# A change to a kernel

A Trainium2 kernel in raw Bass. Each change is traced through the code before it is run; then its result is given, and at the end why.

## The inputs

From the reference program:

~~~python
D_MODEL = 1024
BATCH = 1
SEQ = 1024
DEPTH = 1
D_MIX = D_MODEL
D_A = D_MIX // 2
D_B = D_MIX - D_A
CHUNK = 128
H_A = 4
HD_A = D_A // H_A
H_B = 4
HD_B = D_B // H_B
CONV_W = 31
D_FF = 4 * D_MODEL
IN_COLS = 2 * D_A + 2 * D_B
EPS = 1e-6
DEPTH_2 = 2
N_A_LAYERS = DEPTH_2 // 2
N_B_LAYERS = DEPTH_2 - N_A_LAYERS
QB = 128
DA_HEAD_DIM = 64
DA_HEADS = D_MODEL // (2 * DA_HEAD_DIM)
DA_QK = DA_HEADS * 2 * DA_HEAD_DIM
DA_V = DA_HEADS * 2 * DA_HEAD_DIM
DA_IN = 2 * DA_QK + DA_V + DA_V
LAMBDA_INIT = tuple(0.8 - 0.6 * math.exp(-0.3 * l) for l in range(N_A_LAYERS))
SB_HEAD_DIM = 64
SB_HEADS = D_MODEL // SB_HEAD_DIM
SB_W = SB_HEADS * SB_HEAD_DIM
SB_IN = SB_W + SB_W
ROPE_THETA = 500000.0
ROT_DIM = DA_HEAD_DIM // 4
RMS_EPS = 1e-6
_drawn_inputs = setup_inputs
def setup_inputs(seed=0):
    out = dict(first_inputs(seed))
    for name, value in second_inputs(seed + 1).items():
        if name != "x":
            out[name + "_2"] = value
    return out
def setup_inputs(seed=0):
    import zlib
    import numpy as np
    out = dict(_drawn_inputs(seed))
    spreads = {}
    factors = {'sgu_ln_g': 3.856,
     'sgu_ln_b': 8.0,
     'conv_ln_b': 4.939,
     'a_norm_2': 4.021,
     'a_q_norm_2': 8.0,
     'a_k_norm_2': 8.0,
     'a_lq1_2': 7.542,
     'a_lk1_2': 5.4,
     'a_lk2_2': 4.772,
     'a_subln_2': 6.245,
     'kv_norm_2': 7.005,
     'b_norm_2': 7.102}
    for name, (base, spread) in spreads.items():
        noise = np.random.default_rng([zlib.crc32(name.encode()), seed]).standard_normal(out[name].shape)
        drawn = base * np.exp(spread * noise) if base else spread * noise
        out[name] = __import__('jax').numpy.asarray(drawn.astype(out[name].dtype))
    for name, factor in factors.items():
        out[name] = (out[name] * factor).astype(out[name].dtype)
    return out
~~~

## The kernel

This version passes the check below. Parts that the changes do not touch are left out, as marked.

~~~python
import math
from contextlib import ExitStack
import concourse.bass as bass
from concourse import mybir
F32 = mybir.dt.float32
F16 = mybir.dt.float16
BF16 = mybir.dt.bfloat16
I32 = mybir.dt.int32
ALU = mybir.AluOpType
ACT = mybir.ActivationFunctionType
AX = mybir.AxisListType
P = 128
S = 1024
D = 1024
NT = S // P
# ... lines 16 to 31 left out
    def up(self, *key, by=1):
        self.n += by
        self.value[key] = self.n
        return self.sem, by
    def at(self, *key):
        return self.sem, self.value.get(key, 1)
    def last(self):
        return self.sem, self.n
class Nothing:
    def then_inc(self, sem, by):
        return self
class Program:
    def __init__(self, engine=None):
        self.engine, self.passed = engine, {}
    def wait_ge(self, sem, value):
        if sem and self.passed.get(sem.name, 0) < value:
            self.passed[sem.name] = value
            if self.engine:
                self.engine.wait_ge(sem, value)
# ... lines 51 to 62 left out
    def tensor_copy(self, *a):
        return self.engine.tensor_copy(*a) if self.engine else Nothing()
    def tensor_tensor(self, *a):
        return self.engine.tensor_tensor(*a) if self.engine else Nothing()
    def tensor_scalar(self, *a):
        return self.engine.tensor_scalar(*a) if self.engine else Nothing()
    def scalar_tensor_tensor(self, out, in0, scalar, in1, op0, op1):
        if not self.engine:
            return Nothing()
        return self.engine.scalar_tensor_tensor(out=out, in0=in0, scalar=scalar, in1=in1, op0=op0, op1=op1)
# ... lines 73 to 78 left out
    def reciprocal(self, *a):
        return self.engine.reciprocal(*a) if self.engine else Nothing()
# ... lines 81 to 89 left out
        self.turn, self.place, self.held, self.before, self.emptied = 0, {}, {}, {}, {}
# ... lines 91 to 101 left out
    def ap(self, key):
        return self.aps[self.place.get(key, 0)]
    def empty(self, keys, signal, *mark):
        up = signal.up(*mark)
        for key in keys:
            self.emptied[key] = signal.last()
        return up
# ... lines 109 to 138 left out
def block_kernel(nc, A):
    ctx = ExitStack()
    with ctx:
# ... lines 142 to 144 left out
        def sig(name):
            if name not in signals:
                signals[name] = Signal(ctx.enter_context(nc.semaphore("s_" + name)))
            return signals[name]
# ... lines 149 to 153 left out
        WS = RG[:, 8192:16384]
        ident = sb("ident", [P, P])
        ones = sb("ones", [P, P])
        OV = sb("OV", [P, 2304])
# ... lines 158 to 172 left out
        lamt = sb("lamt", [P, 8])
# ... lines 174 to 180 left out
        oss = sb("oss", [P, 16])
# ... lines 182 to 184 left out
        banks = Banks(PS)
# ... lines 186 to 190 left out
        def col(i, n=1):
            return scl[:, i:i + n]
# ... lines 193 to 279 left out
        AT = [OV[:, 0:1024], WS[:, 7168:8192]]
        def ea(u):
            return RG[:, 512 * u:512 * u + 512] if u < 4 else EA[u % 4]
        def e2(u):
            return RG[:, 2048 + 512 * u:2560 + 512 * u] if u < 3 else E2[u % 3]
        X3 = view_kt(R3)
        K2 = R1[:, :].bitcast(F16).rearrange("p (s k n) -> p s k n", s=2, k=8)
        V2 = view_kt(R2)
        Q2 = R3[:, 0:8192].bitcast(F16).rearrange("p (s k n) -> p s k n", s=2, k=8)
        EB = [WS[:, 1024 * i:1024 * i + 1024] for i in range(4)]
        EC = [WS[:, 4096 + 1024 * i:5120 + 1024 * i] for i in range(3)]
        AT2 = [OV[:, 1024 * i:1024 * i + 1024] for i in range(2)]
        def kept(u):
            return EB[2 + u] if u < 2 else EC[u % 3]
        XB3 = view_kt(R1)
        OUT = [R3[:, 1024 * i:1024 * i + 1024] for i in range(8)]
        turned_taps = 16
        taps_order = ([(0, w) for w in range(1, 11)]
                      + [(m, w) for w in range(1, TAPS - 10) for m, w in ((0, w + 10), (1, w))]
                      + [(m, w) for w in range(1, 11) for m, w in ((1, w + 20), (2, w))]
                      + [(2, w) for w in range(11, TAPS)] + [(3, w) for w in range(turned_taps + 1, TAPS)])
        ao_order = [(c, n, mi) for c in range(2) for n in range(2) for mi in range(4)]
        out_order = [(n, c, mi) for n in range(2) for c in range(2) for mi in range(4)]
        half_first = [(mi, n) for n in range(2) for mi in range(4)]
        tile_first = [(mi, n) for mi in range(4) for n in range(2)]
        q_units = [(c, t) for c in range(2) for t in range(4)] + [(c, t) for c in range(2) for t in range(4, 8)]
        qk_units = [(0, c, t) for c, t in q_units] + [(1, c, t) for c in range(2) for t in range(NT)]
        da_groups = [(i, range(h, h + n)) for i in range(NT) for n in [(4, 2, 1, 1, 1, 1, 1, 1)[i]]
                     for h in range(0, 8, n)]
        da_first = sum(i < 4 for i, _ in da_groups)
        def da_bank(u, c):
            if u < da_first:
                return 2 * (u % 3) + c
            return 2 * ((da_first + 2 * (u - da_first) + c) % 3)
        def da_width(u):
            i, hs = da_groups[u]
            return len(hs) * 128 * (i + 1)
        def da_scores(u, c):
            b = da_bank(u, c)
# ... lines 319 to 324 stand in the diff
                     for n in [(8, 4, 2, 2, 1, 1, 1, 1)[i]] for h in range(0, 16, n)]
        sb_last = {i: max(u for u, (j, _) in enumerate(sb_groups) if j == i) for i in range(NT)}
        sb_pieces = range(22, 30)
        def piece(a, u):
            at = 512 * (u - sb_pieces[0])
            return a[:, at:at + 512]
        def sb_pitch(i):
            return (128, 256, 512, 512)[i] if i < 4 else 1024
        def sb_scores(u):
            i, hs = sb_groups[u]
            z = PS[:, 1024 * (u % 3):1024 * (u % 3) + len(hs) * sb_pitch(i)]
            return z.rearrange("p (h k) -> p h k", h=len(hs))[:, :, 0:width(i)]
        def by_head(buffer, u):
            i, hs = sb_groups[u]
            return buffer[:, 0:len(hs) * width(i)].rearrange("p (h k) -> p h k", h=len(hs))
        def halves(n):
            return [(s, 512 * s, min(512, n - 512 * s)) for s in range((n + 511) // 512)]
        def sb_halves(u):
            i, hs = sb_groups[u]
            return halves(len(hs) * width(i))
        def width(i):
            return 128 * (i + 1)
        def down_order(c, n):
            return [("down", c, mi, n) for mi in range(8)]
        ff_middle = {c: down_order(c - 2, 0) + down_order(c - 2, 1) for c in range(2, 8)}
        ff_end = [down_order(6, 0), down_order(7, 0), down_order(6, 1) + down_order(7, 1)]
        def tensor(e):
            full = sig("bank_full")
            def product_t(i, m, n, rhs, key, bank=None, ready=None, between=None):
                b = banks.take(key) if bank is None else banks.take_at(key, bank)
                e.wait_ge(*sig("weight").at(i))
                e.wait_ge(*banks.free(key))
                last = 3 if w_wide(i) else 7
                for k in range(last + 1):
                    if between and k == 4:
                        between()
# ... lines 361 to 597 left out
            def up(c):
                for z, (mi, n) in enumerate(half_first):
                    if c == 0 and z == 2:
                        spread("norm2", 1)
                    product_t(UP[c], mi, n, h_rhs, ("up", c, mi, n), ready=h_ready("norm2", n),
                              between=(lambda: sums("norm2", 1)) if (c, z) == (0, 1) else None)
# ... lines 604 to 660 left out
            def scores(u):
                i, hs = da_groups[u]
                w = width(i)
                for c in range(2):
                    for q in range(0, da_width(u), 512):
# ... lines 666 to 676 left out
                    mm = [e.matmul(z[c][:, w - 128:w], identb[:, :], maskb[:, :], start=False, stop=True,
                                   skip_group_check=True) for c in range(2)]
                for c in range(2):
                    mm[c].then_inc(*full.up("za", u, c))
            def turn_a(v, part):
                if 0 <= v < N and part < len(halves(da_width(v))):
                    s, at, n = halves(da_width(v))[part]
                    b = banks.take_at(("ta", v, s), 6)
                    e.wait_ge(*sig("joined_a").at(v))
                    e.wait_ge(*banks.free(("ta", v, s)))
                    for x in range(0, n, 128):
                        mm = e.transpose(b[:, x:x + 128], ea(v)[:, at + x:at + x + 128], ident[:, :])
                    mm.then_inc(*full.up("ta", v, s))
            N = len(da_groups)
            scores(0)
            scores(1)
            product_n(28, NT - 1, ("gg", NT - 1, 0), bank=6)
            scores(2)
            product_n(29, NT - 1, ("gg", NT - 1, 1), bank=7)
            for u in range(2, N + 3):
                if u == 2:
                    scores(3)
                if 4 <= u < N:
                    scores(u)
                turn_a(u - 2, 0)
                if u == N + 2:
                    for i in range(4):
                        finish_turn(i, 0, i)
                if u >= 3:
                    v = u - 3
                    i, hs = da_groups[v]
                    for x, h in enumerate(hs):
                        if h % 4 == 0:
                            banks.take_at(("pva", i, h // 4), 7)
                            e.wait_ge(*banks.free(("pva", i, h // 4)))
                            e.wait_ge(*sig("bank_act").at("vv", 1, NT - 1))
# ... lines 713 to 719 stand in the diff
                turn_a(u - 2, 1)
                if u == N + 2:
                    for i in range(4):
                        finish_turn(i, 1, (i + 4) % 6)
            for z, (c, n, mi) in enumerate(ao_order):
                if z in (2, 3):
                    for i in (2 * z, 2 * z + 1):
                        finish_turn(i, 0)
                        finish_turn(i, 1)
                if z == 13:
                    sums("kv_norm_2", 0)
                if z == 14:
                    spread("kv_norm_2", 0)
                if z == 4:
                    banks.turn = 0
                product_t(30 + c, mi, n, h_rhs, ("ao", c, mi, n), bank=(2, 3, 4, 5)[z] if z < 4 else None,
                          ready=lambda k: sig("bank_dve").at("ot", 4 * n + 3, 1 if n else k // 4))
            for c in range(2):
                for z, (mi, n) in enumerate(half_first if c == 0 else tile_first):
                    if c == 0 and z == 1:
                        sums("kv_norm_2", 1)
                    if c == 0 and z == 2:
                        spread("kv_norm_2", 1)
                    product_t(32 + c, mi, n, h_rhs, ("k2", c, mi, n), ready=h_ready("kv_norm_2", n))
            for t in range(NT):
                for c in range(2):
                    product_n(34 + c, t, ("v2", c, t))
                if t == 4:
                    spread("b_norm_2", 0)
            for c in range(2):
                for z, (mi, n) in enumerate(half_first if c == 0 else tile_first):
                    if c == 0 and z == 0:
                        spread("b_norm_2", 1)
                    product_t(36 + c, mi, n, h_rhs, ("q2", c, mi, n), ready=h_ready("b_norm_2", n))
            for t in range(NT - 1):
# ... lines 755 to 767 left out
            def scores(groups):
# ... lines 769 to 777 left out
                for two in range(0, len(items), 2):
                    pair = items[two:two + 2]
                    w = width(pair[0][1])
# ... lines 781 to 798 left out
            N = len(sb_groups)
# ... lines 800 to 804 left out
            for u in range(1, N + 2):
                if u == 1:
                    scores([3])
                elif 2 < u < N - 1:
# ... lines 809 to 812 left out
                for part in range(2):
                    if 1 <= u < N + 1 and part < len(sb_halves(u - 1)):
# ... lines 815 to 822 left out
                    if u >= 2:
# ... lines 824 to 827 left out
                        for x, h, j in blocks[mid:] if part else blocks[:mid]:
# ... lines 829 to 833 left out
                            at = width(i) * x + 128 * j
# ... lines 835 to 868 left out
        def vector(e):
            full, step = sig("bank_full"), sig("dve_step")
            def measure(i):
                e.wait_ge(*sig("raw1" if i == 1 else "raw").at(i))
                e.tensor_reduce(w_col(i, 0), w_raw(i), AX.X, ALU.max,
                                apply_absolute_value=True).then_inc(*sig("w_peak").up(i))
            def power(inv, f, top, bits=14, key=None):
# ... lines 876 to 882 left out
                return e.reciprocal(f, inv)
# ... lines 884 to 904 left out
            def first_factor():
# ... lines 906 to 911 left out
                e.reciprocal(w_col(0, 2), w_inv(0)).then_inc(*sig("w_factor").up(0))
# ... lines 913 to 921 left out
            def feed(i, use):
                if (i, use) in LOW:
                    convert_low(LOW[i, use])
                if (i, use) in MEASURE:
                    measure(MEASURE[i, use])
# ... lines 927 to 934 left out
            def inverse(name, n):
                e.wait_ge(*sig("root").at(name, n))
                e.reciprocal(rs[:, 4 * n:4 * n + 4], st[:, 4 * n:4 * n + 4]).then_inc(*step.up())
# ... lines 938 to 960 left out
            def residual(X, k, n, key, i, j=0):
# ... lines 962 to 964 left out
                e.scalar_tensor_tensor(x, banks.ap(key), w_scale(i, j), x, ALU.mult,
                                       ALU.add).then_inc(*banks.empty([key], sig("bank_dve"), *key))
# ... lines 967 to 982 left out
            e.reciprocal(rs[:, 0:4], st[:, 0:4]).then_inc(*step.up())
# ... lines 984 to 991 left out
            def tokens_scale():
                e.wait_ge(*sig("x_root").at(1))
                e.reciprocal(rs[:, 4:8], st[:, 4:8]).then_inc(*step.up())
# ... lines 995 to 1034 left out
            def run_taps(k):
                for m, w in taps_order[taken[0]:taken[0] + k]:
                    first = turned_taps if m == 3 else 0
                    if w == first + 1:
                        e.wait_ge(*sig("glu").at(m, 1))
                        e.tensor_scalar(MIX[:, 4 + m, :], G[:, m, first:first + S], tap(first, m), gain("conv_b", m),
                                        ALU.mult, ALU.add).then_inc(*sig("conv_dve").up(m, first))
                    e.wait_ge(*sig("conv_dve").at(m, w - 1))
                    e.scalar_tensor_tensor(MIX[:, 4 + m, :], G[:, m, w:w + S], tap(w, m), MIX[:, 4 + m, :], ALU.mult,
                                           ALU.add).then_inc(*sig("conv_dve").up(m, w))
# ... lines 1045 to 1056 left out
            for j in range(3):
# ... lines 1058 to 1061 left out
                else:
                    e.scalar_tensor_tensor(bias_parts, bias_part, ident[0:3, j:j + 1], bias_parts, ALU.mult,
                                           ALU.add).then_inc(*step.up())
# ... lines 1065 to 1073 left out
            e.tensor_tensor(col(28), col(28), col(27), ALU.add).then_inc(*step.up())
# ... lines 1075 to 1106 left out
            e.tensor_tensor_reduce(LB0[:, 128:192], LB0[:, 128:192], LB0[:, 192:256], 1.0, 0.0, ALU.mult, ALU.add,
                                   lamt[:, 0:1])
            e.tensor_tensor_reduce(LB0[:, 256:320], LB0[:, 256:320], LB0[:, 320:384], 1.0, 0.0, ALU.mult, ALU.add,
                                   lamt[:, 1:2]).then_inc(*sig("lambda_sums").up())
            def attention_gains():
                e.wait_ge(*sig("lambda_exp").at())
                e.tensor_scalar(lamt[:, 4:5], lamt[:, 3:4], -LAM0, None, ALU.add).then_inc(*step.up())
                e.wait_ge(*step.last())
                e.tensor_tensor(lamt[:, 5:6], lamt[:, 4:5], lamt[:, 2:3], ALU.subtract).then_inc(*step.up())
# ... lines 1116 to 1146 left out
            e.reciprocal(rs[:, 16:24], st[:, 16:24]).then_inc(*step.up())
            for t in range(NT):
                e.wait_ge(*sig("v_gain").at(t))
                e.wait_ge(*step.last())
                e.scalar_tensor_tensor(V[:, t, :], V[:, t, :], rs[:, 16 + t:17 + t], lnb, ALU.mult,
                                       ALU.add).then_inc(*sig("v_norm").up(t))
# ... lines 1153 to 1178 left out
            def centre_factor(mi):
                c = 24 + 8 * mi
                e.wait_ge(*sig("bank_act").at("csum", mi))
                e.reciprocal(rs[:, c:c + 8], st[:, c:c + 8]).then_inc(*step.up())
# ... lines 1183 to 1210 left out
            def out_residual(part, n, c, mi):
# ... lines 1212 to 1214 left out
                e.scalar_tensor_tensor(x, banks.ap(key), col(31 + c) if part else w_scale(4 + c), x, ALU.mult,
                                       ALU.add).then_inc(*banks.empty([key], sig("bank_dve"), *key))
# ... lines 1217 to 1265 left out
            def up(c):
                for z in range(8):
                    if c == 0 and z == 1:
                        inverse("norm2", 1)
                        diagonal(("norm2", 0), ("norm2", 1), 4)
                    if c == 0 and z in (2, 3):
                        normalize("norm2", 1, XT, lambda k: SQ2n[:, k, :], range(4 * z - 8, 4 * z - 4))
                    feed(UP[c], z + 1)
                    if z == 0:
                        h_scale(UP[c], "norm2")
                    for y in range(z + 1) if c == 0 and z == 3 else [z] if c or z > 3 else []:
                        ff_square(c, y)
                e.wait_ge(*sig("ff_square").last())
                e.tensor_reduce(col(112 + c % 2), col(96 + 8 * (c % 2), 8), AX.X,
                                ALU.max).then_inc(*sig("ff_peak").up(c))
# ... lines 1281 to 1293 left out
            def final_factors(n):
                c = 4 * n
                e.wait_ge(*sig("final_root").at(n))
                e.reciprocal(rs[:, c:c + 4], st[:, c:c + 4]).then_inc(*step.up())
# ... lines 1298 to 1303 left out
                e.reciprocal(rs[:, 8 + c:12 + c], st[:, 8 + c:12 + c]).then_inc(*step.up())
# ... lines 1305 to 1341 left out
            def qk_norm(u):
# ... lines 1343 to 1350 left out
                e.tensor_reduce(oss[:, 0:8], g3(sqb), AX.X, ALU.add).then_inc(*sig("qk_sum").up(u))
# ... lines 1352 to 1359 left out
                e.reciprocal(orr[:, 8:16], orr[:, 0:8]).then_inc(*step.up())
# ... lines 1361 to 1398 left out
            for t in range(NT):
                if t == 0:
                    h_scale(28, "a_norm_2")
                    h_scale(29, "a_norm_2")
                    measure(30)
# ... lines 1404 to 1418 left out
                e.wait_ge(*sig("o_rs").at(0))
                e.tensor_tensor(o3, o3, r3, ALU.mult).then_inc(*sig("o_gated_dve").up(i, g))
            def finish_mean(bt4):
                l1, m = l_sum(0, 4 * bt4, 0, 32), oss2[:, 32 * bt4:32 * bt4 + 32]
                e.wait_ge(*sig("exp").at(da_first - 1 if bt4 == 0 else len(da_groups) - 1, 1))
                e.tensor_tensor(l1, l1, l1, ALU.mult).then_inc(*step.up())
                e.wait_ge(*step.last())
                e.wait_ge(*sig("o_sum").at(4 * bt4 + 3, 1))
                e.scalar_tensor_tensor(m, l1, EPS * P, m, ALU.mult, ALU.add).then_inc(*sig("o_mean").up(bt4))
            def finish_root(bt4):
                e.wait_ge(*sig("o_root").at(bt4))
                if bt4:
                    e.wait_ge(*sig("o_gated_dve").at(3, 1))
                e.reciprocal(rs[:, 32:64], st[:, 32:64]).then_inc(*sig("o_rs").up(bt4))
            def finish_factor():
                e.wait_ge(*sig("o_top").at())
                e.tensor_scalar(col(124), col(124), math.sqrt(P), None, ALU.mult).then_inc(*step.up())
                e.wait_ge(*step.last())
                power(col(61), col(125), col(124)).then_inc(*sig("o_factor").up())
            def finish_low(i, g):
                key = ("ot", i, g)
                e.wait_ge(*sig("o_high").at(i, g))
                low_half(HT[:, i, g, 0, :, :], HT[:, i, g, 1, :, :],
                         banks.ap(key).rearrange("p (k q) -> p k q", k=4), col(125)).then_inc(
                    *banks.empty([key], sig("bank_dve"), *key))
            def top(u, sides):
                n, w = len(da_groups[u][1]), width(da_groups[u][0])
                c, m = sides[0], da_scale(u, sides[0])
                if len(sides) == 2:
                    b = 512 * da_bank(u, 0)
                    z = PS[:, b:b + 1024].rearrange("p (c k) -> p c k", c=2)[:, :, 0:n * w]
                    z = z.rearrange("p c (h k) -> p c h k", h=n)
                    m = mx[:, m:m + 2 * n]
                    out = m.rearrange("p (c h) -> p c h", c=2)
                else:
                    z, m = da_scores(u, c), mx[:, m:m + 1]
# ... lines 1455 to 1460 stand in the diff
                    top(u, (0, 1))
                elif u < N:
                    top(u, (0,))
                    top(u, (1,))
# ... lines 1465 to 1483 stand in the diff
                    gg = GG[:, i, cols512(g)]
                    c0 = 8 * i + 4 * g
                    e.wait_ge(*full.at("pva", i, hs[-1]))
                    e.wait_ge(*sig("gg_gain").at(i))
                    e.wait_ge(*sig("o_square").at(i, g))
                    e.tensor_tensor(gg, banks.ap(("pva", i, g)), gg, ALU.mult).then_inc(
                        *banks.empty([("pva", i, g)], sig("o_out"), i, g))
                    e.tensor_reduce(oss2[:, c0:c0 + 4], sqb.rearrange("p (h e) -> p h e", h=4), AX.X,
                                    ALU.add).then_inc(*sig("o_sum").up(i, g))
                if da_first <= u < da_first + 8:
                    j = u - da_first
                    e.wait_ge(*sig("raw").at(31))
                    e.tensor_reduce(col(112 + j), w_raw(31)[:, 512 * j:512 * j + 512], AX.X, ALU.max,
                                    apply_absolute_value=True).then_inc(*step.up())
                if u == da_first + 8:
                    e.wait_ge(*step.last())
                    e.tensor_reduce(w_col(31, 0), col(112, 8), AX.X, ALU.max).then_inc(*sig("w_peak").up(31))
                if da_first + 9 <= u < da_first + 13:
                    t, g = NT - 2 + (u - da_first - 9) // 2, (u - da_first - 9) % 2
                    e.wait_ge(*sig("gg_gain").at(t))
                    e.tensor_reduce(col(29 + u - da_first), GG[:, t, cols512(g)], AX.X, ALU.max,
                                    apply_absolute_value=True).then_inc(*step.up())
                if u == da_first + 13:
                    e.wait_ge(*step.last())
                    e.tensor_reduce(col(123), col(32, 10), AX.X, ALU.max).then_inc(*sig("o_peak").up())
                if u == da_first + 5:
                    finish_mean(0)
                if u == da_first + 16:
                    finish_factor()
                if u == da_first + 11:
                    factor(31)
                if u == N:
# ... lines 1516 to 1521 stand in the diff
            finish_root(1)
            for i in (4, 5, 6):
                finish_tile(i)
            for z, (c, n, mi) in enumerate(ao_order):
                if z in (2, 3):
                    for i in (2 * z, 2 * z + 1):
                        finish_low(i, 0)
                        finish_low(i, 1)
                if z == 4:
                    convert_low(31)
                if z == 13:
                    inverse("kv_norm_2", 0)
                    diagonal(("final_g", 1), ("kv_norm_2", 0), 0)
                if z % 8 == 0:
                    scale(30 + c, col(61))
                if z == 0:
                    e.wait_ge(*sig("x_back").at())
                residual(X3, 4 * c + mi, n, ("ao", c, mi, n), 30 + c)
                feed(30 + c, z % 8 + 1)
                if z >= 14:
                    normalize("kv_norm_2", 0, X3, lambda k: SQ2[:, k, :], range(4 * z - 56, 4 * z - 52))
            for c in range(2):
                for z, (mi, n) in enumerate(half_first if c == 0 else tile_first):
                    if c == 0 and z == 1:
                        inverse("kv_norm_2", 1)
                        diagonal(("kv_norm_2", 0), ("kv_norm_2", 1), 4)
                    if c == 0 and z in (2, 3):
                        normalize("kv_norm_2", 1, X3, lambda k: SQ2n[:, k, :], range(4 * z - 8, 4 * z - 4))
                    feed(32 + c, z + 1)
                    bank_low(("k2", c, mi, n), K2[:, 1, 4 * c + mi, cols512(n)])
                e.wait_ge(*sig("weight").at(32 + c))
                e.tensor_scalar(ksc[:, c:c + 1], w_inv(32 + c), HINV[:, 4:5], 2.0 ** 37, ALU.mult,
                                ALU.mult).then_inc(*sig("ksc").up(c))
            def b_h(n, before):
                diagonal(before, ("b_norm_2", n), 4 * n)
# ... lines 1557 to 1578 left out
            measure(40)
# ... lines 1580 to 1592 left out
            N = len(sb_groups)
# ... lines 1594 to 1603 left out
            for u in range(N + 3):
                if u != 3:
                    gated(u - 3)
                if u < N:
                    i, hs = sb_groups[u]
                    w, n = width(i), len(hs)
# ... lines 1610 to 1614 left out
                if u < N:
                    i, hs = sb_groups[u]
                    w = width(i)
# ... lines 1618 to 1638 left out
            for c in range(2):
                for t in range(NT):
# ... lines 1641 to 1649 left out
                    if (t, c) == (NT - 1, 1):
                        for x in range(2):
# ... lines 1652 to 1654 left out
                            e.scalar_tensor_tensor(h, banks.ap(key)[:, 0:256], cc, h, ALU.mult,
                                                   ALU.add).then_inc(*banks.empty([key], sig("bank_dve"), *key))
                    else:
                        e.wait_ge(*full.at("fo", t, c))
                        e.scalar_tensor_tensor(o, banks.ap(("fo", t, c)), cc, o, ALU.mult, ALU.add).then_inc(
                            *banks.empty([("fo", t, c)], sig("bank_dve"), "fo", t, c))
                    if (c, t) == (0, 1):
                        measure(41)
                    if (c, t) == (0, 3):
                        convert(41)
        def scalar(e):
            full = sig("bank_full")
            def convert(i):
# ... lines 1668 to 1671 left out
                if i == 31:
                    e.wait_ge(*full.at("pva", NT - 1, 7))
                    e.wait_ge(*sig("joined_a").at(len(da_groups) - 1))
# ... lines 1675 to 1716 left out
            e.activation(lamt[:, 6:7], epst[:, 0:1], ACT.Sqrt)
# ... lines 1718 to 1777 left out
            e.activation(lamt[:, 2:4], lamt[:, 0:2], ACT.Exp).then_inc(*sig("lambda_exp").up())
# ... lines 1779 to 1883 left out
            def up(c):
                for z in range(8):
                    if c == 0 and z == 1:
                        root("norm2", 1)
                    if c == 0 and z in (2, 3):
                        normalize("norm2", 1, lambda k: SQ2n[:, k, :], range(4 * z - 8, 4 * z - 4))
                    feed(UP[c], z + 1)
                    for y in range(z + 1) if c == 0 and z == 3 else [z] if c or z > 3 else []:
                        ff_relu(c, y)
                    if c == 0 and z == 4:
                        total(7)
# ... lines 1895 to 1938 left out
            def qk_square(u):
# ... lines 1940 to 1947 left out
                e.activation(orr[:, 0:8], oss[:, 0:8], ACT.Sqrt, bias=epst[:, 0:1], scale=1.0 / 64).then_inc(
# ... lines 1949 to 1994 left out
            e.activation(lamt[:, 7:8], epst[:, 0:1], ACT.Exp).then_inc(*sig("table").up())
# ... lines 1996 to 2005 left out
                e.activation(st[:, 32:64], oss2[:, 32 * bt4:32 * bt4 + 32], ACT.Sqrt, scale=1.0 / P).then_inc(*sig("o_root").up(bt4))
            def turned(v, part):
                if 0 <= v < N and part < len(halves(da_width(v))):
                    s, at, n = halves(da_width(v))[part]
                    e.wait_ge(*full.at("ta", v, s))
                    if v >= 2:
                        i, hs = da_groups[v - 2]
                        e.wait_ge(*full.at("pva", i, hs[-1]))
                    e.copy(AT[v % 2][:, at:at + n], banks.ap(("ta", v, s))[:, 0:n]).then_inc(
                        *banks.empty([("ta", v, s)], sig("turned_a"), v, s))
            def exp(u, c):
                i, hs = da_groups[u]
                w = width(i)
                out = ea(u) if c == 0 else e2(u)
                e.wait_ge(*sig("top_a").at(u, c) if u >= da_first else sig("top_a").at(u, 1))
                if c == 0 and u >= 4:
                    e.wait_ge(*full.at("ta", u - 4, halves(da_width(u - 4))[-1][0]))
                if c == 1 and u >= 3:
                    e.wait_ge(*sig("joined_a").at(u - 3))
                held = [("za", u, c, q) for q in range(0, da_width(u), 512)]
                if c == 0 or u >= da_first:
                    m = da_scale(u, c)
                    m = mx[:, m:m + len(hs) * (1 if u >= da_first else 2)]
                    e.wait_ge(*sig("constants").at("ssc"))
                    e.activation(m, m, ACT.Copy, scale=ssc).then_inc(*sig("top_scaled").up(u, c))
                    e.wait_ge(*sig("top_scaled").at(u, c))
                for x, h in enumerate(hs):
                    j = da_scale(u, c, x)
                    ex = e.activation(out[:, w * x:w * x + w], da_scores(u, c)[:, w * x:w * x + w], ACT.Exp,
                                      bias=mx[:, j:j + 1], scale=ssc, accum_out=l_sum(c, i, h))
                ex.then_inc(*banks.empty(held, sig("exp"), u, c))
            N = len(da_groups)
            for u in range(N + 4):
                if u == 0:
                    e.wait_ge(*sig("weight").at(30))
                if u < N:
# ... lines 2042 to 2048 stand in the diff
                    bo = banks.ap(("pva", i, g))
                    e.wait_ge(*full.at("pva", i, hs[-1]))
                    if (i, g) != (0, 0):
                        e.wait_ge(*(sig("o_sum").at(i, 0) if g else sig("o_sum").at(i - 1, 1)))
                    e.activation(sqb, bo, ACT.Square).then_inc(*sig("o_square").up(i, g))
                if u < N:
                    exp(u, 1)
                if u == 2:
                    gate_silu(NT - 1)
                    e.wait_ge(*sig("table").at())
                    e.activation(lamt[:, 7:8], epst[:, 0:1], ACT.Exp)
                    turned(0, 0)
                if u >= 2:
                    turned(u - 1, 0)
                for x in {N + 1: range(4), N + 2: range(4, 8)}.get(u, ()):
                    finish_high(x % 4, x // 4)
            finish_root(1)
            convert(31)
            for z, (c, n, mi) in enumerate(ao_order):
                if z in (2, 3):
                    for i in (2 * z, 2 * z + 1):
                        finish_high(i, 0)
                        finish_high(i, 1)
                if z == 13:
                    root("kv_norm_2", 0)
                square("kv_norm_2", n, 4 * c + mi, X3, sig("bank_dve").at("ao", c, mi, n))
                feed(30 + c, z % 8 + 1)
                if z >= 14:
                    normalize("kv_norm_2", 0, lambda k: SQ2[:, k, :], range(4 * z - 56, 4 * z - 52),
                              full.at("ao", 1, 3, 0))
            for c in range(2):
                for z, (mi, n) in enumerate(half_first if c == 0 else tile_first):
                    if c == 0 and z == 1:
                        root("kv_norm_2", 1)
                    if c == 0 and z in (2, 3):
# ... lines 2084 to 2128 left out
            def turned(v, part):
                if 0 <= v < N and part < len(sb_halves(v)):
                    s, at, n = sb_halves(v)[part]
                    e.wait_ge(*full.at("tb", v, s))
                    if v >= 2:
                        i, hs = sb_groups[v - 2]
                        e.wait_ge(*full.at("pvb", i, hs[-1]))
                    e.copy(AT2[v % 2][:, at:at + n], banks.ap(("tb", v, s))[:, 0:n]).then_inc(
                        *banks.empty([("tb", v, s)], sig("turned_b"), v, s))
# ... lines 2138 to 2141 left out
            N = len(sb_groups)
            for u in range(N + 4):
                if u < N:
# ... lines 2145 to 2152 left out
                if u == 3:
                    turned(0, 0)
                    turned(0, 1)
                    turned(1, 0)
                if u > 3:
                    turned(u - 2, 1)
                if u < N:
# ... lines 2160 to 2172 left out
                if u == 3:
                    turned(1, 1)
                if u > 2:
                    turned(u - 1, 0)
# ... lines 2177 to 2194 left out
        def gpsimd(e):
            def across(top, peak):
                return e.partition_all_reduce(top, peak, P, bass.bass_isa.ReduceOp.max)
            def measure(i):
                if i in BOUNDED:
                    return
                e.wait_ge(*sig("w_peak").at(i))
                across(w_col(i, 1), w_col(i, 0)).then_inc(*sig("w_top").up(i))
            def total(i):
                e.wait_ge(*sig("w_sum").at(i))
                across(w_col(i, 1), w_col(i, 0)).then_inc(*sig("w_top").up(i))
            def feed(i, use):
                if (i, use) in MEASURE:
                    measure(MEASURE[i, use])
            def add_square(name, n, k):
                for j in range(2 if name == "final" else 1):
# ... lines 2211 to 2213 left out
                    if k:
                        acc = squares_at(name, n, 0, j)
                        e.tensor_tensor(acc, acc, squares_at(name, n, k, j), ALU.add).then_inc(
                            *sig("square_sum_0" if j == 0 and name == "final" else "square_sum").up(name, n, k))
            e.wait_ge(*sig("gain_peak").at())
            across(scl[:, 12:18], scl[:, 6:12]).then_inc(*sig("gain_top").up("norms"))
            across(scl[:, 26:28], scl[:, 24:26]).then_inc(*sig("gain_top").up("conv"))
            e.wait_ge(*sig("w_peak").at(0))
            across(col(78, 2), col(72, 2)).then_inc(*sig("w_top").up(0))
# ... lines 2223 to 2225 left out
            across(col(90), col(86)).then_inc(*sig("gated_top").up())
# ... lines 2227 to 2231 left out
            def up(c):
                for z in range(8):
                    feed(UP[c], z + 1)
                e.wait_ge(*sig("ff_peak").at(c))
                across(col(121 + c % 2), col(112 + c % 2)).then_inc(*sig("ff_top").up(c))
# ... lines 2237 to 2245 left out
                feed(DOWN[7], j + 1)
                add_square("final", 0, j)
            for j, key in enumerate(ff_end[2]):
                feed(DOWN[key[1]], j % 8 + 9)
                if j >= 8:
                    add_square("final", 1, j - 8)
            g3 = lambda a: a.rearrange("p (g d) -> p g d", g=8)
            for u, (which, c, t) in enumerate(qk_units):
                q = qkb(u)
                e.wait_ge(*sig("qk_scaled").at(u))
                if u:
                    e.wait_ge(*sig("rotated").at(u - 1))
                cc = rope[:, t, 0:16].rearrange("p (o d) -> p o d", o=1).broadcast_to([P, 8, 16])
                ns = rope[:, t, 16:24].rearrange("p (o d) -> p o d", o=1).broadcast_to([P, 8, 8])
                sn = rope[:, t, 24:32].rearrange("p (o d) -> p o d", o=1).broadcast_to([P, 8, 8])
                r3 = lambda i: rp[:, i, :].rearrange("p (g d) -> p g d", g=8)
                e.wait_ge(*sig("rope_in").at())
                e.tensor_tensor(r3(0), g3(q)[:, :, 0:16], cc, ALU.mult)
                e.tensor_tensor(r3(1)[:, :, 0:8], g3(q)[:, :, 8:16], ns, ALU.mult)
                e.tensor_tensor(r3(1)[:, :, 8:16], g3(q)[:, :, 0:8], sn, ALU.mult).then_inc(*sig("pool_step").up())
                e.wait_ge(*sig("pool_step").last())
                e.tensor_tensor(g3(q)[:, :, 0:16], r3(0), r3(1), ALU.add).then_inc(*sig("rotated").up(u))
                feed(22 + 2 * which + c, t + 1)
            for c in range(2):
                for t in range(NT):
                    feed(26 + c, t + 1)
            e.wait_ge(*sig("constants").at("subln"))
            for t in range(NT):
                gg = GG[:, t, :].rearrange("p (h e) -> p h e", h=8)
                e.wait_ge(*sig("bank_act").at("gg", t, 1))
                e.tensor_tensor(gg, gg, subln.rearrange("p (o e) -> p o e", o=1).broadcast_to([P, 8, P]),
                                ALU.mult).then_inc(*sig("gg_gain").up(t))
            def finish_tile(i):
                r3 = rs[:, 32 + 8 * (i % 4):40 + 8 * (i % 4)].rearrange("p (h o) -> p h o", o=1).broadcast_to([P, 8, P])
                o3 = GG[:, i, :].rearrange("p (h e) -> p h e", h=8)
# ... lines 2281 to 2289 stand in the diff
                feed(30 + c, z % 8 + 1)
            for c in range(2):
                for z in range(8):
                    feed(32 + c, z + 1)
            for t in range(NT):
                for c in range(2):
                    feed(34 + c, t + 1)
            for c in range(2):
                for z in range(8):
                    feed(36 + c, z + 1)
            measure(40)
            for i in range(NT):
                e.wait_ge(*sig("g_peak").at(i))
                across(col(32 + i), col(24 + i)).then_inc(*sig("g_top").up(i))
            measure(41)
        def sync(e):
            def load(i):
                name = "raw1" if i == 1 else "raw"
                if i > 1:
                    e.wait_ge(*sig("weight").at(0 if i == 2 else i - 1))
                if i == 31:
                    e.wait_ge(*sig("bank_full").at("ta", 3, 0))
                    e.wait_ge(*sig("joined_a").at(2))
                e.dma_start(w_raw(i).rearrange("p (k n) -> p k n", k=4 if w_wide(i) else 8),
                            w_source(i)).then_inc(*sig(name).up(i, by=16))
            for t in range(NT):
                if t == 4:
                    for j in range(2):
                        e.dma_start(w_raw(0)[:, 2048 * j:2048 * j + 2048].rearrange("p (k n) -> p k n", k=4),
                                    w_source(0)[:, 4 * j:4 * j + 4, :]).then_inc(
                            *(sig("raw").up(0, 1, by=16) if j else sig("raw0").up(0, 0, by=16)))
                    e.wait_ge(*sig("x_in1").at())
                e.dma_start(X0[:, t, :], A["x"][0, 128 * t:128 * t + 128, :]).then_inc(*sig(f"x_in{t}").up(by=16))
            load(1)
            e.dma_start(cent, A["c_cent"]).then_inc(*sig("small_in").up(by=16))
# ... lines 2325 to 2337 left out
            e.wait_ge(*sig("bank_full").at("za", len(da_groups) - 1, 1))
# ... lines 2339 to 2391 left out
    row, col = i[:, None], i[None, :]
# ... lines 2393 to 2420 left out
~~~

## The check

Each version is built for the chip and then run in the instruction-level simulator with its race detector on. The run must end, and the outputs must be finite and agree with the reference within bounds. A version can fail by a data race, a semaphore race, a deadlock, NaN or inf, wrong values, a read of memory that it has not written, or a refusal by the build. The simulator fills memory that was never written with NaN and refuses most reads of bytes that still belong to an earlier tile.

## Change 1, to the kernel above

~~~diff
--- before.py
+++ after.py
@@ -319,6 +319,8 @@
             return PS[:, 512 * b:512 * b + da_width(u)]
         def da_scale(u, c, x=0):
             return 8 * (u % 4) + c * len(da_groups[u][1]) + x
+        def da_ratio(v, j, n):
+            return oss[:, 8 * (v % 2) + 4 * j:8 * (v % 2) + 4 * j + n]
         def l_sum(c, i, h, n=1):
             return ls[:, 64 * c + 8 * i + h:64 * c + 8 * i + h + n]
         sb_groups = [(i, [*range(h, h + n, 2), *range(h + 1, h + n, 2)]) for i in range(NT)
@@ -713,7 +715,7 @@
                         bo = banks.ap(("pva", i, h // 4))
                         for j in range(i + 1):
                             at = width(i) * x + 128 * j
-                            e.wait_ge(*sig("turned_a").at(v, at // 512))
+                            e.wait_ge(*(sig("turned_late").at(v) if at // 512 else sig("turned_a").at(v, 0)))
                             mm = e.matmul(bo[:, 128 * (h % 4):128 * (h % 4) + 128], AT[v % 2][:, at:at + 128],
                                           VV[:, j, 128 * h:128 * h + 128], start=(j == 0), stop=(j == i))
                     mm.then_inc(*full.up("pva", i, hs[-1]))
@@ -1455,6 +1457,15 @@
                     out = m
                 e.wait_ge(*full.at("za", u, sides[-1]))
                 e.tensor_reduce(out, z, AX.X, ALU.max, negate=True).then_inc(*sig("top_a").up(u, sides[-1]))
+            def turned_late(v):
+                if 0 <= v < N and len(halves(da_width(v))) == 2:
+                    s, at, n = halves(da_width(v))[1]
+                    e.wait_ge(*full.at("ta", v, s))
+                    if v >= 2:
+                        i, hs = da_groups[v - 2]
+                        e.wait_ge(*full.at("pva", i, hs[-1]))
+                    e.tensor_copy(AT[v % 2][:, at:at + n], banks.ap(("ta", v, s))[:, 0:n]).then_inc(
+                        *banks.empty([("ta", v, s)], sig("turned_late"), v))
             N = len(da_groups)
             for u in range(N + 4):
                 if u < da_first:
@@ -1465,19 +1476,16 @@
                 if 1 <= u < N + 1:
                     v = u - 1
                     i, hs = da_groups[v]
-                    w, n = width(i), len(hs)
-                    a, a2 = ea(v), e2(v)
-                    ri, ro = oss[:, 8 * (v % 2):8 * (v % 2) + n], oss[:, 8 * (v % 2) + 4:8 * (v % 2) + 4 + n]
+                    n = len(hs)
                     e.wait_ge(*sig("exp").at(v, 1))
-                    e.reciprocal(ri, l_sum(1, i, hs[0], n)).then_inc(*step.up())
+                    if v >= 2:
+                        e.wait_ge(*sig("joined_a").at(v - 2))
+                    e.reciprocal(da_ratio(v, 0, n), l_sum(1, i, hs[0], n)).then_inc(*step.up())
                     e.wait_ge(*step.last())
-                    e.scalar_tensor_tensor(ro, l_sum(0, i, hs[0], n), lamt[:, 5:6], ri, ALU.mult,
-                                           ALU.mult).then_inc(*step.up())
-                    e.wait_ge(*step.last())
-                    for x in range(n):
-                        ax = a[:, w * x:w * x + w]
-                        join = e.scalar_tensor_tensor(ax, a2[:, w * x:w * x + w], ro[:, x:x + 1], ax, ALU.mult, ALU.add)
-                    join.then_inc(*sig("joined_a").up(v))
+                    e.scalar_tensor_tensor(da_ratio(v, 1, n), l_sum(0, i, hs[0], n), lamt[:, 5:6], da_ratio(v, 0, n),
+                                           ALU.mult, ALU.mult).then_inc(*sig("ratio").up(v))
+                if u <= N:
+                    turned_late(u - 2)
                 if 3 <= u < N + 3 and da_groups[u - 3][1][-1] % 4 == 3:
                     i, hs = da_groups[u - 3]
                     g = hs[-1] // 4
@@ -1516,6 +1524,7 @@
                     finish_root(0)
                     for x in range(8):
                         finish_half(x % 4, x // 4)
+                    turned_late(N - 1)
                     for x in range(8):
                         finish_low(x % 4, x // 4)
             finish_mean(1)
@@ -2042,7 +2051,6 @@
                     exp(u, 0)
                 if u == N:
                     finish_root(0)
-                turned(u - 2, 1)
                 if 3 <= u < N + 3 and da_groups[u - 3][1][-1] % 4 == 3:
                     i, hs = da_groups[u - 3]
                     g = hs[-1] // 4
@@ -2281,9 +2289,25 @@
                 e.wait_ge(*sig("o_rs").at(i // 4))
                 e.wait_ge(*sig("o_out").at(i, 1))
                 e.tensor_tensor(o3, o3, r3, ALU.mult).then_inc(*sig("o_gated_pool").up(i))
-            measure(31)
-            e.wait_ge(*sig("o_peak").at())
-            across(col(124), col(123)).then_inc(*sig("o_top").up())
+            def join(v):
+                i, hs = da_groups[v]
+                w = width(i)
+                e.wait_ge(*sig("ratio").at(v))
+                e.wait_ge(*sig("exp").at(v, 1))
+                n = len(hs)
+                for x in range(n):
+                    b = e2(v)[:, w * x:w * x + w]
+                    e.tensor_scalar(b, b, da_ratio(v, 1, n)[:, x:x + 1], None, ALU.mult).then_inc(*sig("pool_step").up())
+                e.wait_ge(*sig("pool_step").last())
+                a, b = ea(v)[:, 0:n * w], e2(v)[:, 0:n * w]
+                e.tensor_tensor(a, a, b, ALU.add).then_inc(*sig("joined_a").up(v))
+            for v in range(len(da_groups)):
+                join(v)
+                if v == da_first + 8:
+                    measure(31)
+                if v == da_first + 13:
+                    e.wait_ge(*sig("o_peak").at())
+                    across(col(124), col(123)).then_inc(*sig("o_top").up())
             finish_tile(7)
             for z, (c, n, mi) in enumerate(ao_order):
                 add_square("kv_norm_2", n, 4 * c + mi)
~~~

### Trace

1. Hunks in order.
   - New helper `da_ratio(v, j, n)`: `oss[:, 8*(v%2)+4*j : +n]`.
   - Tensor `pva` loop: second-half blocks wait `turned_late(v)`, the others `turned_a(v, 0)`.
   - Vector: new `turned_late(v)` copies bank 6 into `AT[v%2][:, 512:]`.
   - Vector: the join is removed; it now writes ratios and raises `ratio`, with a new wait on `joined_a(v-2)`; `turned_late(u-2)` follows for `u <= N`.
   - Vector at `u == N`: `turned_late(N-1)` between `finish_half` and `finish_low`.
   - Scalar: `turned(u-2, 1)` removed.
   - GpSimd: new `join(v)` on `ea`, `e2`, `oss`, raising `joined_a`; `measure(31)` and the `o_top` reduction move inside its loop.

2. Counts. Groups per tile are 2, 4, 8, 8, then 8 for each of tiles 4 to 7, so N = 54 and `da_first` = 22. Widths for v < 22 are 512, 512, 384, 512; from v = 22 they are 640, 768, 896, 1024. Only v >= 22 has two halves, each with one head. `at` is 512 and n is 128 to 512, so a copy ends within the 1024 columns of `AT`.

3. Does `da_ratio` match the old addresses? The old `ri` began at `8*(v%2)` and `ro` at that plus 4. With n at most 4, j=0 covers 0..3 and j=1 covers 4..7. The bytes are the same.

4. Can the ratios be overwritten while GpSimd reads them? v and v+2 share a slot. Vector runs `wait_ge(joined_a.at(v - 2))` before the reciprocal, and `joined_a(v-2)` comes after every ratio read of that join. The second Vector instruction follows `step.last()`, so it reads a finished reciprocal. Those two waits close the WAR and RAW pair.

5. Inside `join(v)`: it waits `ratio(v)` and `exp(v, 1)`. Scalar raises `exp` for (v,0) and then (v,1) on one semaphore; the Trainium skill describes its queue as strict FIFO, so the count covers both buffers. Each `tensor_scalar` scales a head of `e2` in place by a `[P,1]` column and increments `pool_step`; the add waits for the last count. For v=0, four scalings precede one 512-column add; for v=22 one precedes a 640-column add. The skill's GPSIMD page warns that consecutive Pool instructions are no barrier between cores; the wait stands between them, and all operands keep their own partitions. SBUF only, so no PSUM operand reaches GpSimd. The value is e + ratio*e2, as before.

6. Reuse of `e2` and `ea`. `exp(u,1)` waits `joined_a(u-3)`, which follows the add reading and the scalings writing `e2`. `exp(u,0)` waits the last `ta(u-4)` half, whose first half waited `joined_a(u-4)`. Raw load 31 still waits `ta(3,0)` and `joined_a(2)`; `convert(31)` waits the last join and the last `pva`. Moving the writer keeps these orders under the same name.

7. The late copy. It waits `full.at("ta", v, 1)`, so bank 6 is complete, and `pva(v-2)`, so the prior reader of the `AT` slot is done. Scalar writes 0..511 and Vector 512 upward, disjoint bytes. The matmul with `at`=512 (j=4 for tile 4) waits `turned_late(v)`; j=0..3 wait `turned_a(v,0)`. The printed Scalar calls still produce `turned(0,0)` at u=2 and `turned(u-1,0)` thereafter, so every v has its key in order.

8. Bank 6 as a PSUM hazard: `turn_a(v,1)` waits for `("ta",v,0)` to be emptied by Scalar, and `turn_a(v+1,0)` for `("ta",v,1)` emptied by Vector through `banks.empty(..., sig("turned_late"), v)`. The Scalar read of the first half thus ends before the second half is written, and the Vector read before the next group. The body of `free` is left out, but it is called by key at each take.

9. Start-up deadlock? GpSimd must finish `gg_gain(7)` before `join(0)`, which needs `bank_act("gg",7,1)`. The printed `gate_silu(NT-1)` is in Scalar trip 2, after `exp(2,1)`; its body is not printed. Its predecessors need `top_a(0..2)`; Vector supplies these before trip 3, where the first `joined_a(0)` wait occurs. `exp(0..2,1)` has no joined wait. Tensor issues both gg products before its loop. `turned(0,0)`, which needs `joined_a(0)`, stands after `gate_silu`. No cycle is visible.

10. A middle trip, u=30. Vector: `top(30)`, ratio(29) after `exp(29,1)`, then `turned_late(28)`. That waits `ta(28,1)` at Tensor trip 30, which needs `pva(27)` and `turned(28,0)` from Scalar trip 29. `pva(27)` needs `turned_late(27)` from Vector trip 29. `turned(28,0)` needs `ta(28,0)`, behind `scores(30)`, which needs `exp(28,1)` and `exp(29,0)`, both earlier in Scalar's order, and `joined_a(28)`, whose ratio came in Vector trip 29. Where `pva` starts a new four-head set, bank 7 is freed by `o_out` one Vector trip earlier, whose `o_square` precedes the needed Scalar copy. Every dependency points backwards.

11. GpSimd's inserted reductions. After join(30), `measure(31)` needs `w_peak(31)`, raised at Vector trip 30, before ratio(31). `factor(31)` runs at trip 33. After join(35) the peak wait is met by trip 35, and `finish_factor` is at trip 38. Neither reverses a dependency.

12. The last trips. At u=54 Vector issues ratio(53), `turned_late(52)`, `finish_root(0)`, the halves, then `turned_late(53)`. Its `ta(53,1)` comes from Tensor trip 55, needing join(53), `pva(52)` and `turned(53,0)` of Scalar trip 54: all available. Could `finish_low` block it? It comes after; `finish_high` for it needs Tensor trip 56, where the second set of turns follows `pva(53)`, which needs `turned_late(53)`, already issued. Placing the copy before `finish_low` is what avoids a cycle. At u=55 and later the `u <= N` guard prevents a duplicate.

13. Removed waits: Vector's `step.last()` after the ratio is gone. GpSimd's `ratio` wait takes its place for the consumer. `finish_mean(0)` squares sums at trip 27, long after `joined_a(21)` was awaited; `finish_mean(1)` follows `turned_late(53)`, which depends on ratio(53).

14. Legality: the Vector copy reads one fp32 PSUM operand and writes SBUF; the Pool scalar form matches the printed `tensor_scalar` argument order. One new semaphore name each for `ratio` and `turned_late`; the total is not printed.

15. No fault was found. The riskiest access is GpSimd's read of `oss` against Vector's rewrite two groups later, closed by `e.wait_ge(*sig("joined_a").at(v - 2))`; next is the last `turned_late(N - 1)`, closed by its place before `finish_low`. The forecast is a pass, with residual doubt over unprinted bodies such as `gate_silu`.

Verdict before the run: it passes the check (chance of passing: 86 in 100).

### Result

The version passed the check. It also gave the right result on a Trainium2 chip.

## Why change 1 passed

A near version deadlocked:

~~~text
DeadlockException: Deadlock detected!
simulate(): machine quiescent with 42 timeline(s) still parked — deadlock:
  core 0 I-147: parked on SemWait { wait: SyncWait { sync_type: semaphore, id: 106, ant_name: Some("s_weight"), wait_mode: sem_ge_imm, wait_value: Some(35), wait_reg: None }, receive_overhead_ns: 0 }
  core 0 I-15515: parked on SemWait { wait: SyncWait { sync_type: semaphore, id: 124, ant_name: Some("s_turned_late"), wait_mode: sem_ge_imm, wait_value: Some(32), wait_reg: None }, receive_overhead_ns: 29 }
[cut]
~~~

From that version to this one:

~~~diff
--- before.py
+++ after.py
@@ -1485,5 +1485,6 @@
                     e.scalar_tensor_tensor(da_ratio(v, 1, n), l_sum(0, i, hs[0], n), lamt[:, 5:6], da_ratio(v, 0, n),
                                            ALU.mult, ALU.mult).then_inc(*sig("ratio").up(v))
-                turned_late(u - 2)
+                if u <= N:
+                    turned_late(u - 2)
                 if 3 <= u < N + 3 and da_groups[u - 3][1][-1] % 4 == 3:
                     i, hs = da_groups[u - 3]
@@ -1524,4 +1525,5 @@
                     for x in range(8):
                         finish_half(x % 4, x // 4)
+                    turned_late(N - 1)
                     for x in range(8):
                         finish_low(x % 4, x // 4)
~~~

The easiest place to break is the end of the Vector loop. There are N = 54 groups, and those from `da_first` = 22 to 53 have a second half, so `turned_late(53)` is the 32nd increment. Tensor trip 56 runs `finish_turn(i, 0, i)`, then the last `pva`, which waits for that increment, and only then `finish_turn(i, 1, (i + 4) % 6)`. On Vector, `finish_low(x % 4, x // 4)` for x = 4..7 waits on `o_high(i, 1)`, which follows those second turns.

The near version made the last copy through `turned_late(u - 2)` at u = 55, after all eight `finish_low` calls of u = 54. Vector then waits for turns that Tensor issues only after the copy Vector has not reached. The message fits: I-15515 is parked on `s_turned_late` at 32, likely the last `pva`. The `s_weight` wait of I-147 is likely downstream.

This version puts `turned_late(N - 1)` before the `finish_low` loop, and `if u <= N:` stops a second copy of group 53 at u = 55. The rule comes from the code: a wait must not stand ahead, on its own queue, of the instruction it depends on. Elsewhere `joined_a.at(v - 2)` guards the ratios, and the `pool_step` wait orders scaling and add.

The trace in hindsight. The forecast was right. Step 12 decided it: it asked whether `finish_low` could block, followed `pva(53)` to `turned_late(53)`, and said the copy's place "avoids a cycle", which the near run bears out. Steps 8 and 9 rested partly on the left-out bodies of `free` and `gate_silu`, and step 14 on an unprinted semaphore total. The simulator pass settles those doubts for this build and run; the stated chip result separately shows a right result there.

To carry over. When the last trips of a pipelined copy move to another engine's queue, check that the final copy is issued before any wait on that queue that depends, through other engines, on the copy's reader.
